# A change to a kernel

A Trainium2 kernel in raw Bass. Each change is traced through the code before it is run; then its result is given, and at the end why.

## The inputs

From the reference program:

~~~python
D_MODEL = 1024
BATCH = 1
SEQ = 512
DEPTH = 2
GRID_W = 64
CTX_LEN = 256
HEAD_DIM = 64
MIX_HALF = D_MODEL // 2
N_MOD = 9
D_FF = ((8 * D_MODEL // 3 + 127) // 128) * 128
EPS = 1e-6
ROPE_THETA = 10000.0
NEG = -1e30
N_EVEN = (DEPTH + 1) // 2
N_ODD = DEPTH // 2
A_HEADS = MIX_HALF // HEAD_DIM
A_KV_HEADS = A_HEADS // 4
WINDOW = 128
A_BLOCK = 128
A_W = A_HEADS * HEAD_DIM
A_KV = A_KV_HEADS * HEAD_DIM
B_GROUPS = MIX_HALF // HEAD_DIM
B_CHUNK = 128
B_W = B_GROUPS * HEAD_DIM
EVEN_SPLIT = [A_W, A_W + A_KV, A_W + 2 * A_KV, A_W + 2 * A_KV + B_W]
EVEN_IN = A_W + 2 * A_KV + 2 * B_W
EVEN_MIX = A_W + B_W
POOL_WINDOWS = (2, 4, 8, 16)
C_GROUPS = len(POOL_WINDOWS)
C_W = MIX_HALF
C_GROUP_W = C_W // C_GROUPS
D_HEADS = MIX_HALF // HEAD_DIM
D_W = D_HEADS * HEAD_DIM
NA_ROWS = 8
NA_COLS = 16
ODD_SPLIT = [C_W, C_W + D_W, C_W + 2 * D_W]
ODD_IN = C_W + 3 * D_W
ODD_MIX = C_W + D_W
DEPTH_2 = 1
HEAD_DIM_2 = 128
DN_HEADS = D_MODEL // 256
CONV_WIDTH = 4
CHUNK = 64
def setup_inputs(seed=0):
    out = dict(first_inputs(seed))
    for name, value in second_inputs(seed + 1).items():
        if name != "x":
            out[name + "_2"] = value
    return out
def setup_inputs(seed=0):
    import zlib
    import numpy as np
    out = dict(_drawn_inputs(seed))
    spreads = {}
    factors = {'ctx': 2.836,
     'a_q_gain': 8.0,
     'a_k_gain': 8.0,
     'a_sink': 8.0,
     'b_v_gain': 7.67,
     'b_bias': 3.44,
     'c_scale': 2.851,
     'd_q_gain': 8.0,
     'd_k_gain': 8.0,
     'd_rpb': 8.0,
     'norm_w_2': 5.685,
     'dn_dt_bias_2': 8.0,
     'dn_norm_w_2': 8.0,
     'q_norm_w_2': 8.0,
     'k_norm_w_2': 8.0}
    for name, (base, spread) in spreads.items():
        noise = np.random.default_rng([zlib.crc32(name.encode()), seed]).standard_normal(out[name].shape)
        drawn = base * np.exp(spread * noise) if base else spread * noise
        out[name] = jnp.asarray(drawn.astype(out[name].dtype))
    for name, factor in factors.items():
        out[name] = (out[name] * factor).astype(out[name].dtype)
    return out
~~~

## The kernel

This version passes the check below. Parts that the changes do not touch are left out, as marked.

~~~python
import concourse.bass as bass
from concourse import mybir
import math
import numpy as np
from contextlib import ExitStack
P = 128
D = 1024
KD = D // P
TX, TC = 512, 256
T = TX + TC
TZ = T + 2
ZROW = T + 64
# ... lines 13 to 26 left out
HF = TX - P
# ... lines 28 to 57 left out
        self.words = 2 * 512 if stage.name == "ada" else stage.chunks * P
# ... lines 59 to 115 left out
def build(nc, t):
# ... lines 117 to 123 left out
    with ctx:
# ... lines 125 to 129 left out
        def sb(name, at, shape, dt=f32):
            return nc.alloc_sbuf_tensor_at(name, [P] + list(shape), dt, offset=at)
        def words(*shape):
            return 4 * int(np.prod(shape))
# ... lines 134 to 155 left out
        ident = small("ident", [P])
        ones = small("ones", [P])
        sel64 = small("sel64", [38])
        sel128 = small("sel128", [38])
# ... lines 160 to 163 left out
        eps_c = small("eps_c", [4])
# ... lines 165 to 168 left out
        cols = small("cols", [64])
# ... lines 170 to 178 left out
        psum = ctx.enter_context(nc.psum_tensor("psum", [P, 4096], f32))
        assert place["at"] <= nc.sbuf_usable_end, place["at"]
        AQ, AK, BV, DQ, DK, CS, NW2, DNW, QN, KN, SINK, QS = 0, 1, 2, 6, 7, 8, 12, 20, 21, 24, 27, 43
# ... lines 182 to 235 left out
        o2 = R_AT + words(8, TX) + words(8, T)
        ovt = sb("ovt", o2, [6, 512])
        NEARLY = 3
        zl_early = sb("zl_early", o2, [NEARLY, ZROW], f32r)
        assert NEARLY * ZROW <= 6 * 512
        nbias = sb("nbias", o2 + words(6, 512), [2, 768])
        o3 = o2 + words(6, 512) + words(2, 768)
        od_pt = sb("od_pt", o3, [2, 512])
        PADP = TX + 16
        pa = sb("pa", o3, [3, PADP])
        wpool = sb("wpool", o3 + words(3, PADP), [4, P])
        orr = sb("orr", o3 + words(3, PADP) + words(4, P), [80])
        assert o3 + words(3, PADP) + words(4, P) + words(80) <= R_AT + words(23, T)
        assert 2 * 512 <= 3 * PADP
        od_s = sb("od_s", SCR_AT, [3, 512])
        UROW = TX + 64
        zuh = sb("zuh", R_AT + words(2 * NHID, T), [KD, UROW], f32r)
        zul = sb("zul", R_AT + words(NHID + 2, T), [KD, UROW], f32r)
        ztmp = sb("ztmp", R_AT + words(2, T), [2, T])
        assert KD * UROW <= (NHID - 2) * T and 2 * NHID * T + KD * UROW <= 23 * T
        osq = sb("osq", SCR_AT + words(2, T), [2, T])
        DW = TX + 4
        dn = sb("dn", R_AT, [12, DW])
        d2 = R_AT + words(12, DW)
        dz = sb("dz", d2, [4, TX])
        d3 = d2 + words(4, TX)
        names = ["vb", "kbe", "ke", "et", "lt", "at_", "tt", "uu", "xx", "uc", "wt", "vn", "qe"]
        dnbs = [{}, {}]
        for i, n_ in enumerate(names):
            dnbs[0][n_] = sb("dn0_" + n_, d3 + words(i, 512), [4, P])
        d4 = d3 + words(len(names), 512)
        state = sb("state", d4, [3, 4, P])
        d5 = d4 + words(3, 512)
        assert d5 <= R_AT + R_SIZE, (d5 - R_AT)
        dmask = sb("dmask", SCR_AT, [9, P])
        cacc = sb("cacc", SCR_AT + words(9, P), [2, TX])
        zhf = sb("zhf", ZH_AT, [KD, ZROW])
        zlf = sb("zlf", ZL_AT, [KD, ZROW])
        d6 = d5 + words(512)
        wconv = sb("wconv", d6, [12, 4])
        wba = sb("wba", d6 + words(48), [KD, NBA])
        wbah = sb("wbah", d6 + words(48 + 64), [KD, NBA], f32r)
        wbal = sb("wbal", d6 + words(48 + 128), [KD, NBA], f32r)
        assert d6 + words(48 + 192) <= R_AT + words(23, T)
        for i, n_ in enumerate(names):
            dnbs[1][n_] = sb("dn1_" + n_, H_AT + words(i, 512) if i < 12 else d5, [4, P])
        dsq = sb("dsq", d3, [2, TX])
        drr = sb("drr", d3 + words(2, TX), [2, TX])
        odnh = sb("odnh", R_AT, [4, TX], f32r)
        odnl = sb("odnl", R_AT + words(4, TX), [4, TX], f32r)
        sx = [sb("sx0", R_AT + words(4096), [9, TX]), sb("sx1", H_AT, [9, TX])]
        s2 = R_AT + words(4096 + 9 * TX)
        svt = sb("svt", s2, [3, 4, P])
        sw_s = sb("sw_s", s2 + words(12, P), [2, 768])
        sw_pt = sb("sw_pt", s2 + words(12, P) + words(2, 768), [2, 768])
        s3 = s2 + words(12, P) + words(4, 768)
        oswa = sb("oswa", s3, [4, TX])
# ... lines 293 to 299 stand in the diff
        osh = sb("osh", R_AT, [4, TX], f32r)
        osl = sb("osl", R_AT + words(4, TX), [4, TX], f32r)
        szt = sb("szt", R_AT + words(4096), [4, TX])
        gs = sb("gs", R_AT + words(6144), [8, TX])
        outb = sb("outb", R_AT + words(10240), [4, D])
        made = {}
        def S(name):
            if name not in made:
                made[name] = ctx.enter_context(nc.semaphore(name))
            return made[name]
        raw_loaded = [S(f"raw_loaded{c}") if c % 2 == 0 else S(f"ada_loaded{c}") for c in range(2 * NRAW)]
        w_hi, w_lo, tile_done, drained = S("w_hi"), S("w_lo"), S("tile_done"), S("drained")
        x_in = [S(f"inputs_loaded{a}") for a in range(3)]
        silu_done, gate_scaled = S("silu_done"), S("gate_scaled")
        mod_loaded, mod_read = x_in[:2], S("mod_read")
        f_made, snapped, f_read, f_gate, f_silu = [S(x) for x in
            ("weight_forms_made", "products_copied", "products_read", "gates_scaled", "gates_silu")]
        n_sd, NORM_OF_FFN = S("norm_sd"), [0, 2, 3, 5]
        def done(n, step=None):
            tile = TILES[n]
            return tile.p + (tile.steps if step is None else tile.order.index(step) + 1)
        DR, SILU, last_in, slot, banks = {}, {}, {}, 1, {}
        DUOS = []
        READS, COPIES = [0], [0]
        for tile in PROD:
            if isinstance(tile, Pair):
                s = tile.s = len(DUOS)
                DUOS.append(tile)
                read, copied = READS[s], COPIES[s]
                odd = (tile.stage.tiles - 1 - tile.k) % 2
                tile.waits = [[] for _ in range(UNITS)]
                if tile.first:
                    tile.banks, tile.sums_free = {0: 4, 1: 3, 2: 2, 3: 5, 4: 6, 6: 7, 5: 4}, banks.pop(0)
                    assert banks.pop(1) == tile.sums_free
                    tile.waits[5].append((snapped, copied + 1))
                    free = {2: (f_read, read + 1), 3: (f_read, read + 2), 5: (f_read, read + 3), 6: (f_read, read + 5),
                            7: (f_read, read + 6), 4: (f_gate, 3 * s + 2)}
                else:
                    a, b, c = (2, 3, 1) if odd else (4, 5, 0)
                    tile.banks = {0: a, 1: b, 2: a, 3: b, 4: a, 6: a, 5: c}
                    for step, sem, count in ((2, snapped, copied + 1), (3, snapped, copied + 2), (4, snapped, copied + 3),
                                             (6, f_read, read + 2)):
                        tile.waits[step].append((sem, count))
                    free = {a: (f_read, read + 4), b: (f_read, read + 1), c: (f_read, read + 3)}
                for step, bank in sorted(tile.banks.items()):
                    if bank in banks:
                        tile.waits[step].append(banks.pop(bank))
                banks.update(free)
                if tile.first:
                    banks[0] = banks[1] = (n_sd, NORM_OF_FFN[int(tile.stage.name[3])] + 1)
                READS.append(read + (7 if tile.first else 4))
                COPIES.append(copied + (1 if tile.first else 3))
                if not tile.first:
                    last_in[0] = free[c]
                    if odd:
                        last_in[1] = free[a]
                SILU[tile.n] = len(SILU) + 1
# ... lines 357 to 616 left out
        def act_tiles(act, stage, use=None):
# ... lines 618 to 692 left out
        def norm_scale(k):
            if k == 6:
                return lambda c, g: cols[:, NW2 + c:NW2 + c + 1]
# ... lines 696 to 753 left out
        def operand_lo(dve, k, c, scale, shifts=None):
# ... lines 755 to 843 left out
        def norm_sums(pe, k):
            if k == 0:
                pe.wait_ge(x_sq, 6)
                for a in range(T // P):
                    to = NPS[k] + zcol(a).start
                    last = nc.tensor.matmul(psum[:, to:to + P], ssx[:, a:a + 1].to_broadcast([P, P]), ident[:],
# ... lines 850 to 853 left out
            for g, s, e, a in norm_parts(k):
                for i in range(s, e, 256):
                    to = NPS[k] + a + i - s
                    last = nc.tensor.matmul(psum[:, to:to + 256], ones[:], scr[:, SQ_ALL, i:i + 256],
# ... lines 858 to 861 left out
        def norm_logs(act, k):
            act.wait_ge(n_sum, k + 1)
            at = norm_first(k)
            nc.scalar.activation(rf[:, at:T], psum[:, NPS[k] + at:NPS[k] + T], ACT.Ln,
                                 bias=eps_c[:, 0:1], scale=1.0 / D).then_inc(n_sd, 1)
        def norm_roots(act, k):
            at = norm_first(k)
            act.wait_ge(n_sd, k + 1)
            nc.scalar.activation(rf[:, at:T], rf[:, at:T], ACT.Exp, scale=-0.5).then_inc(n_r, 1)
# ... lines 871 to 886 left out
        def unnormed_hi(act, c):
            scale = norm_scale(5)(c, 0)
            if c == 0:
                act.wait_ge(mod_done, MOD_OF_NORM[5])
                layer, kind = NORM_SHIFT[5]
                nc.scalar.activation(zuh[:, :, TX:TX + 2], mod[:, layer, kind, :, 0:1].to_broadcast([P, KD, 2]), ACT.Copy).then_inc(shift_hi, 1)
            nc.scalar.activation(zuh[:, c, 0:TX], h[:, c, 0:TX], ACT.Copy, scale=scale).then_inc(n_hi, 1)
        def unnormed_lo(dve, c):
            scale = norm_scale(5)(c, 0)
            if c == 0:
                dve.wait_ge(shift_hi, shifts_before(5, 0))
                layer, kind = NORM_SHIFT[5]
                nc.vector.tensor_tensor(zul[:, :, TX:TX + 2], mod[:, layer, kind, :, 0:1].to_broadcast([P, KD, 2]), zuh[:, :, TX:TX + 2],
# ... lines 900 to 903 left out
        def normed_hi(act, c):
            layer, kind = NORM_SHIFT[5]
            act.wait_ge(n_t, c + 1)
            nc.scalar.activation(zh[:, c, TC:T], ztmp[:, c % 2, 0:TX], ACT.Identity,
                                 bias=mod[:, layer, kind, c, 0:1], scale=1.0).then_inc(n_hi, 1)
# ... lines 909 to 986 left out
        def formed_act(act, f, up, pairs):
            for k, n in enumerate(up.n):
# ... lines 989 to 1022 left out
                nc.scalar.activation(fgate[:, 1, 0:HF], fgate[:, 1, 0:HF], ACT.Silu,
                                     bias=fgate[:, 1, HF:HF + 1]).then_inc(f_silu, 1)
# ... lines 1025 to 1028 left out
                nc.scalar.activation(fgate[:, 0, 0:TC], fgate[:, 0, 0:TC], ACT.Silu, bias=fgate[:, 0, HF + 1:FW])
                nc.scalar.activation(fgate[:, 0, TC:HF], fgate[:, 0, TC:HF], ACT.Silu,
                                     bias=fgate[:, 0, HF:HF + 1]).then_inc(silu_done, 1)
# ... lines 1032 to 1199 left out
        def ffn_act(act, f):
            k, layer, s = NORM_OF_FFN[f], f // 2, 2 * (f % 2)
            for up, down, pairs in ffn_parts(f):
                def silu(n, j):
# ... lines 1204 to 1212 left out
                    if f == 3 and TILES[n].unnormed:
                        act.wait_ge(gate_scaled, NJ + j // 2 + 1)
                        last = nc.scalar.activation(to[:, 0:TX], to[:, 0:TX], ACT.Silu, bias=gshift[:, j // 2 % 2, 0:1])
# ... lines 1216 to 1218 left out
                    else:
                        act.wait_ge(gate_scaled, pairs + j // 2 + 1)
                        for g, _, _, a in up.parts:
                            part = to[:, a:a + (TX, TC)[g]]
                            last = nc.scalar.activation(part, part, ACT.Silu,
                                                        bias=gshift[:, j // 2 % 2, g:g + 1])
# ... lines 1225 to 1290 left out
        def bc(ap, shape):
            return ap.unsqueeze(2).to_broadcast(shape)
        def mid(ap, n):
            return ap.unsqueeze(1).to_broadcast([P, n, ap.shape[-1]])
        chain = {}
        def link(eng, name, ins):
            chain[name] = chain.get(name, 0) + 1
            ins.then_inc(S(name + "_chain"), 1)
            eng.wait_ge(S(name + "_chain"), chain[name])
# ... lines 1300 to 1302 left out
        first_loads = [(csc, "csc"), (ident, "c_ident")]
        first_in = S("first_loaded")
        const_loads = [(ones, "c_ones"), (sel64, "c_sel64"), (sel128, "c_sel128"), (perm_a, "c_perm_a"),
                       (eps_c, "c_eps"), (ngain, "ngain"),
                       (cols, "cols"), (adab, "adab")]
# ... lines 1308 to 1367 left out
        def ada_columns(pe, b):
            pe.wait_ge(ada_row, b + 1)
            for i in range(4):
                m = ADA_ACC + b % 2 * 512 + i * 2
                last = nc.tensor.matmul(psum[:, m:m + 2], adarow[:, b % 2, i * P:(i + 1) * P], sel128[:, 20:22],
# ... lines 1373 to 1398 left out
        def start_pe(pe):
            pe.wait_ge(first_in, 16 * len(first_loads))
            for a in range(6):
# ... lines 1402 to 1404 left out
                for c in range(KD):
                    last = nc.tensor.transpose(psum[:, a % 2 * 1024 + c * P:a % 2 * 1024 + (c + 1) * P],
                                               xin[:, a, c * P:(c + 1) * P], ident[:])
# ... lines 1408 to 1470 left out
        def token_sums(c, squares, pick):
            for g in range(4):
                r = slice(32 * g, 32 * g + 32)
                last = nc.tensor.matmul(psum[r, c:c + pick.shape[-1]], squares[:, r], pick, start=True, stop=True)
            return last
# ... lines 1476 to 1480 left out
        class Group:
# ... lines 1482 to 1490 left out
            def factors(self, it, a):
                return self.rr[:, 0, it.at + a:it.at + a + 1].to_broadcast([P, P])
# ... lines 1493 to 1501 left out
        def head_sums(pe, gr, i):
            it = gr.items[i]
            pe.wait_ge(hn_sq, it.k + 1)
            for a in range(it.tokens // P):
                c = gr.sums + it.at + a
                last = token_sums(c, gr.sq[:, it.k % 2, a * P:(a + 1) * P], sel128[:, 18:19])
            last.then_inc(hn_mm, 1)
        def head_spread(pe, gr, i):
# ... lines 1510 to 1513 left out
            for a in range(it.tokens // P):
                last = nc.tensor.matmul(spread_at(gr, it)[:, a * P:(a + 1) * P], gr.factors(it, a), ident[:],
                                        start=True, stop=True)
            last.then_inc(hn_bc, 1)
        def heads_pe(pe, name, fill=None):
# ... lines 1519 to 1531 left out
        def head_roots(act, gr):
            act.wait_ge(hn_mm, gr.items[-1].k + 1)
            nc.scalar.activation(gr.rr[:, 0, 0:gr.total], psum[:, gr.sums:gr.sums + gr.total], ACT.Sqrt,
                                 bias=eps_c[:, 0:1], scale=gr.mean).then_inc(hn_sd, 1)
# ... lines 1536 to 1551 left out
        def heads_dve(dve, name, fill=None):
# ... lines 1553 to 1564 left out
        group("dn_o", [Item(dn[:, m, 4:DW], TX, cols[:, DNW:DNW + 1]) for m in range(4)], 1.0 / P, dsq, drr)
# ... lines 1566 to 1586 left out
        def att_pe(pe, name, fill):
            us = units[name]
            for i in range(len(us) + 2):
# ... lines 1590 to 1596 left out
                if 1 <= i < len(us) + 1:
# ... lines 1598 to 1601 left out
                    for j in range(len(u.vals)):
                        last = nc.tensor.transpose(psum[:, PT0 + j * P:PT0 + (j + 1) * P],
                                                   u.probs(j * P, P), ident[:])
# ... lines 1605 to 1615 left out
        def att_act(act, name, fill):
            us = units[name]
            for i in range(len(us) + 2):
# ... lines 1619 to 1625 left out
                if i < len(us):
# ... lines 1627 to 1629 left out
                    nc.scalar.activation(u.probs(0, w), u.probs(0, w), ACT.Exp, bias=nmx[:, k:k + 1],
# ... lines 1631 to 1754 left out
        def item_sums(pe, row, at, pick, sem, sq):
            for a in range(6):
                c = E_SUM + at + a * pick.shape[-1]
                last = token_sums(c, sq[:, a * P:(a + 1) * P], pick)
# ... lines 1759 to 1778 left out
        def qk_root(act, i):
            act.wait_ge(e_sum, i + 1)
            if i < 2:
                nc.scalar.activation(er[:, 6 * i:6 * i + 6], psum[:, E_SUM + 6 * i:E_SUM + 6 * i + 6], ACT.Sqrt,
                                     bias=eps_c[:, 0:1], scale=1.0 / 64).then_inc(e_root, 1)
            else:
                c = 12 * i - 12
                nc.scalar.activation(er[:, c:c + 12], psum[:, E_SUM + c:E_SUM + c + 12], ACT.Sqrt,
                                     bias=eps_c[:, 2:3], scale=1.0).then_inc(e_root, 1)
# ... lines 1788 to 1795 left out
        def k_spread(pe, i):
# ... lines 1797 to 1799 left out
            for a in range(6):
                last = nc.tensor.matmul(psum[:, E_SPR + a * P:E_SPR + (a + 1) * P],
                                        er[:, 6 * i + a:6 * i + a + 1].to_broadcast([P, P]), ident[:],
                                        start=True, stop=True)
            last.then_inc(e_spr, 1)
        def k_norm(dve, i):
            dve.wait_ge(e_spr, i + 1)
            nc.vector.scalar_tensor_tensor(ev[:, KROW + i, :], ev[:, KROW + i, :], cols[:, AK:AK + 1],
# ... lines 1808 to 1821 left out
        def rope(dve, j):
# ... lines 1823 to 1831 left out
            else:
                gain = cols[:, AQ:AQ + 1]
# ... lines 1834 to 1845 left out
        def beside_act(act, run, i, count):
# ... lines 1847 to 1868 left out
            if i in VV_GAIN:
                k = VV_GAIN[i]
                nc.scalar.activation(row(k), row(k), ACT.Copy, scale=cols[:, BV + k:BV + k + 1]).then_inc(v_gained, 1)
            if i == VV_ROOT:
                act.wait_ge(v_sum, 4)
                nc.scalar.activation(vr[:], psum[:, E_SUM + 64:E_SUM + 112], ACT.Sqrt,
                                     bias=eps_c[:, 0:1], scale=1.0 / 64).then_inc(e_root, 1)
# ... lines 1876 to 1896 left out
        def vv_rows_pe(pe, a):
# ... lines 1898 to 1901 left out
            for m in range(4):
                last = nc.tensor.transpose(psum[:, E_MIX + m * P:E_MIX + (m + 1) * P],
                                           ev[:, VVROW + m, a * P:(a + 1) * P], ident[:])
            last.then_inc(vv_tr, 1)
        def vv_rows_dve(dve, a):
# ... lines 1907 to 1910 left out
            nc.vector.tensor_tensor(by_head(vvt[:, a, :]), by_head(psum[:, E_MIX:E_MIX + 512]),
                                    r.unsqueeze(3).to_broadcast([P, 4, 2, 64]), ALU.mult).then_inc(vv_cp, 1)
# ... lines 1913 to 1949 left out
        def even_pe(pe):
# ... lines 1951 to 1962 left out
            for turn in range(EV_TURNS):
# ... lines 1964 to 1967 left out
                if turn == 1:
                    pe.wait_ge(e_kn, 2)
                    for a in range(6):
                        last = nc.tensor.transpose(psum[:, E_VT + a * P:E_VT + (a + 1) * P],
                                                   ev[:, VROW, a * P:(a + 1) * P], ident[:])
# ... lines 1973 to 1987 left out
            def score(i):
# ... lines 1989 to 1996 left out
                for (k_hi, k_lo), c, w in u.keys:
# ... lines 1998 to 2000 left out
                    for at, m in masks:
                        last = nc.tensor.matmul(u.scores(at, P), ident[:], ev_mask[:, m:m + P], start=False,
                                                stop=(at, m) == masks[-1])
                last.then_inc(at_qk, 1)
            def transposes(i):
# ... lines 2006 to 2009 left out
                for j in range(len(u.vals)):
                    last = nc.tensor.transpose(psum[:, E_PT + j * P:E_PT + (j + 1) * P],
                                               u.probs()[:, j * P:(j + 1) * P], ident[:])
                last.then_inc(at_t, 1)
            def values(i):
# ... lines 2015 to 2025 left out
                for u in pair:
                    last = nc.tensor.matmul(psum[u.r, E_INV:E_INV + P], rinv[:, u.k:u.k + 1].to_broadcast([P, 64]),
                                            ident[:], start=True, stop=True)
# ... lines 2029 to 2053 left out
        def even_act(act):
# ... lines 2055 to 2078 left out
            for i in range(NE + 2):
                if i < NE:
                    u = EUNITS[i]
                    act.wait_ge(at_s, i + 1)
                    nc.scalar.activation(u.probs(), u.scores(u.c0, u.w), ACT.Exp, bias=nmx[:, u.k:u.k + 1],
                                         scale=er[:, u.factor:u.factor + 1],
                                         accum_out=rsum[:, u.k:u.k + 1]).then_inc(at_e, 1)
                    nc.scalar.activation(esink[:, u.k:u.k + 1], cols[:, SINK + u.hd:SINK + u.hd + 1], ACT.Exp,
                                         bias=nmx[:, u.k:u.k + 1]).then_inc(at_sink, 1)
# ... lines 2088 to 2105 left out
        def even_dve(dve):
            def along(n, k):
                if k == 2:
                    dve.wait_ge(n_r, 2)
                    nc.vector.tensor_scalar(permqe[:], perm_a[:], cols[:, AQ:AQ + 1], None, ALU.mult).then_inc(e_perm, 1)
                    link(dve, "dve", nc.vector.tensor_scalar(nsinks[:], cols[:, SINK:SINK + 8], -1.0, None, ALU.mult))
# ... lines 2112 to 2195 left out
        class OddUnit:
            def __init__(self, i):
# ... lines 2198 to 2203 left out
                if self.n < 3:
                    at, self.bias = self.n * P, nbias[:, self.hd % 2, 0:512]
                    self.keys = [(k[:, at:at + 256], 0, 256), (k[:, TX:T], 256, 256)]
                    tiles = (self.n, self.n + 1, 4, 5)
                else:
                    self.bias = nbias[:, self.hd % 2, 256:768]
# ... lines 2210 to 2279 left out
        def pool_copy(act, g):
            act.wait_ge(pool_mm, g + 1)
            nc.scalar.activation(h[:, 2 * g:2 * g + 2, TX:T], psum[:, POOL_AT[g]:POOL_AT[g] + TX]
                                 .rearrange("p (a n) -> p a n", a=2), ACT.Copy,
                                 scale=cols[:, CS + g:CS + g + 1]).then_inc(pool_cp, 1)
# ... lines 2285 to 2289 left out
        def q_sum(pe, m):
            pe.wait_ge(o_sq, m + 1)
            for n in range(4):
                c = O_AUX + 8 * m + 2 * n
                last = token_sums(c, query_tile(osq[:, m % 2, 0:TX], n), sel64[:, 18:20])
# ... lines 2295 to 2301 left out
        def k_sum(pe, m):
# ... lines 2303 to 2307 left out
            for a in range(6):
                c = O_AUX + 2 * a
                last = token_sums(c, osq[:, m % 2, a * P:(a + 1) * P], sel64[:, 18:20])
# ... lines 2311 to 2313 left out
        def od_root(act, k):
# ... lines 2315 to 2318 left out
            nc.scalar.activation(f, psum[:, O_AUX:O_AUX + f.shape[-1]], ACT.Sqrt,
                                 bias=eps_c[:, 0:1], scale=1.0 / 64).then_inc(o_factors, 1)
# ... lines 2321 to 2323 left out
        def k_repeat(act, m):
            act.wait_ge(o_factors, factors(m + 1))
            nc.scalar.activation(osq[:, m % 2, :].rearrange("p (n d) -> p n d", n=12),
                                 od_factors(m + 1).unsqueeze(2).to_broadcast([P, 12, 64]),
                                 ACT.Copy).then_inc(o_rep, 1)
        SPANS = ((0, 4), (4, 6))
        def odd_spread(pe, m, part):
# ... lines 2331 to 2334 left out
            for a in range(first, end):
                c = O_AUX + (a - first) * P
                last = nc.tensor.matmul(psum[:, c:c + P], osq[:, m % 2, a * P:(a + 1) * P], ident[:],
                                        start=True, stop=True)
            last.then_inc(o_spr, 1)
        def odd_k_norm(dve, m, part):
# ... lines 2341 to 2343 left out
            nc.vector.scalar_tensor_tensor(k, k, cols[:, DK:DK + 1], psum[:, O_AUX:O_AUX + (end - first) * P],
                                           ALU.mult, ALU.mult).then_inc(o_kn, 1)
        def v_turn(pe, m, part):
# ... lines 2347 to 2352 left out
            for a in range(first, end):
                c = O_AUX + (a - first) * P
                last = nc.tensor.transpose(psum[:, c:c + P], okv[:, 4 + m, a * P:(a + 1) * P], ident[:])
# ... lines 2356 to 2386 left out
        def odd_pe(pe):
# ... lines 2388 to 2430 left out
            def transposes(i):
# ... lines 2432 to 2435 left out
                for j in range(4):
                    last = nc.tensor.transpose(psum[:, O_PT + j * P:O_PT + (j + 1) * P],
                                               u.probs()[:, j * P:(j + 1) * P], ident[:])
# ... lines 2439 to 2485 left out
        def odd_act(act):
# ... lines 2487 to 2510 left out
            for i in range(NO + 3):
                if i < NO:
                    u = OUNITS[i]
                    act.wait_ge(at_s, u.u + 1)
                    nc.scalar.activation(u.probs(), u.probs(), ACT.Exp, bias=nmx[:, u.k:u.k + 1],
# ... lines 2516 to 2558 left out
        def odd_dve(dve):
            link(dve, "dve", nc.vector.tensor_scalar(cols[:, DK:DK + 1], cols[:, DK:DK + 1], cols[:, DQ:DQ + 1], 0.125,
# ... lines 2561 to 2616 left out
            def scale_scores(u):
# ... lines 2618 to 2623 left out
                link(dve, "dve", nc.vector.scalar_tensor_tensor(u.probs(), u.scores(), u.scale, u.bias,
# ... lines 2625 to 2734 left out
        def bank(b, n=512):
# ... lines 2736 to 2767 left out
        def dn_head_pe(pe, a):
# ... lines 2769 to 2775 left out
            for hd in range(4):
                for r in CHUNKS:
                    nc.tensor.matmul(bank4(BET)[r, hd, 64:128], buf["xx"][:, hd, C], CUM[:, r], start=True, stop=True)
                for r in CHUNKS:
                    last = nc.tensor.matmul(bank4(BET)[r, hd, C], buf["uc"][:, hd, C], ident[:, r],
# ... lines 2781 to 2793 left out
            for hd in range(4):
                nc.tensor.transpose(bank4(KT)[:, hd], dn[:, 4 + hd, tok], ident[:])
                last = nc.tensor.transpose(bank4(VT)[:, hd], dn[:, 8 + hd, tok], ident[:])
            last.then_inc(dp.sem, 1)
        def dn_invert_pe(pe, pair):
            w = waiter(pe)
            for a in pair:
# ... lines 2801 to 2803 left out
                for hd in range(4):
                    for r in CHUNKS:
                        last = nc.tensor.matmul(bank4(ROW + a % 2)[r, hd, C], dnbs[a % 2]["uu"][r, hd, C], ident[r, r],
# ... lines 2807 to 2903 left out
        def dn_pair_act(act, pair, fill):
# ... lines 2905 to 2911 left out
            for a in pair:
                buf, sm = dnbs[a % 2], SM + 3 * (a % 2)
                w(dd, "dl", a)
                nc.scalar.activation(dncol[:, sm + 1, 0:4], dncol[:, sm, 0:4], ACT.Exp)
                run(dncol[:, sm + 1, 4:8], dncol[:, sm, 8:12], ACT.Exp)
# ... lines 2917 to 2919 left out
                run(buf["wt"][:], bank4(ROW), ACT.Exp)
                w(dd, "et", a)
                run(buf["et"][:, :, C], buf["et"][:, :, C], ACT.Exp)
# ... lines 2923 to 3017 left out
        def dn_pe(pe):
# ... lines 3019 to 3027 left out
            def fill(count):
                along_pe(pe, run, count)
# ... lines 3030 to 3037 left out
            for a in range(4):
                last = nc.tensor.transpose(psum[:, BA0 + a * NBA:BA0 + (a + 1) * NBA],
                                           drr[0:NBA, 1, a * P:(a + 1) * P], ident[0:NBA, 0:NBA])
# ... lines 3041 to 3058 left out
        def dn_act(act):
# ... lines 3060 to 3081 left out
            def fill(count):
                along_act(act, run, count, lambda s, k: None)
# ... lines 3084 to 3092 left out
            link(act, "act", nc.scalar.activation(dncol[:, SPE, :], dncol[:, SPM, :], ACT.Exp))
            nc.scalar.activation(dncol[:, EAL, 0:4], cols[:, ALOG:ALOG + 4], ACT.Exp)
            nc.scalar.activation(dncol[:, SPE, :], dncol[:, SPE, :], ACT.Ln, bias=eps_c[:, 1:2]).then_inc(sp_s, 1)
# ... lines 3096 to 3118 left out
        def dn_dve(dve):
# ... lines 3120 to 3130 left out
                    ins = nc.vector.scalar_tensor_tensor(c, dn[:, m, 1 + j:1 + j + TX], wconv[:, m, j:j + 1], c,
                                                         ALU.mult, ALU.add)
                    if j < 3:
                        link(dve, "dve", ins)
                ins.then_inc(conv_d, 1)
            drain_to(dve, DI, dn, lead=4, norm=6, then=conv)
            dve.wait_ge(ba_w, 1)
            nc.vector.tensor_tensor(wbal[:], wba[:], wbah[:], ALU.subtract).then_inc(ba_w, 1)
            qk = groups["dn_qk"]
            def norm_two(n, k):
                if k == 0:
                    head_reciprocals(dve, qk)
                else:
                    head_norm(dve, qk, 2 * k - 2)
                    head_norm(dve, qk, 2 * k - 1)
            drain_to(dve, DZ, dz, then=norm_two)
            run = Along(GD)
            def fill(count):
                along_dve(dve, run, count, drain_gate(dve))
            dve.wait_ge(ba_rows, 1)
            nc.vector.tensor_tensor(drr[0:NBA, 1, :], psum[0:NBA, BAR:BAR + TX], rf[0:NBA, TC:T],
                                    ALU.mult).then_inc(ba_cp, 1)
            heads_dve(dve, "dn_qk")
            dve.wait_ge(ba_mm, 1)
            ba = psum[:, BA0:BA0 + 4 * NBA].rearrange("p (a n) -> p a n", a=4)
            row = lambda r: dncol[:, r, :].rearrange("p (a n) -> p a n", a=4)
            dve.wait_ge(sp_s, 1)
            link(dve, "dve", nc.vector.tensor_tensor(row(SPX), ba[:, :, 4:8], mid(cols[:, DTB:DTB + 4], 4), ALU.add))
            link(dve, "dve", nc.vector.tensor_scalar(dncol[:, NAB, :], dncol[:, SPX, :], -1.0, None, ALU.mult))
            nc.vector.tensor_tensor(dncol[:, SPM, :], dncol[:, SPX, :], dncol[:, NAB, :], ALU.min).then_inc(sp_d, 1)
            link(dve, "dve", nc.vector.tensor_scalar(dncol[:, SPX, :], dncol[:, SPX, :], 0.0, -1.0, ALU.max, ALU.mult))
            dve.wait_ge(sp_s, 2)
            link(dve, "dve", nc.vector.tensor_tensor(dncol[:, SPX, :], dncol[:, SPX, :], dncol[:, SPE, :], ALU.subtract))
            nc.vector.memset(state[:, 0], 0.0).then_inc(s_zero, 1)
            ins = nc.vector.tensor_tensor(row(GG), row(SPX), mid(dncol[:, EAL, 0:4], 4), ALU.mult)
            ins.then_inc(gates_d, 1)
            dve.wait_ge(gates_d, 1)
            dve.wait_ge(s_zero, 1)
            dve.wait_ge(dmask_loaded, 32)
            fill(GATES0)
            dve.wait_ge(x_out, 16)
            for buf in dnbs:
                nc.vector.memset(buf["at_"][:], 0.0)
            for pair in PAIRS:
                dn_pair_dve(dve, pair, fill)
            fill(OUT1)
            dve.wait_ge(da.sem, da.at(3, "o"))
            heads_dve(dve, "dn_o", lambda: fill(OUT0))
            after_heads(dve, "dn_o")
            dve.wait_ge(z_silu, 1)
            nc.vector.tensor_tensor(dz[:], dz[:], dn[:, 0:4, 4:DW], ALU.mult).then_inc(dn_fin, 1)
            finish(run, fill)
            dve.wait_ge(dn_hi, 1)
            nc.vector.tensor_tensor(odnl[:], dz[:], odnh[:], ALU.subtract).then_inc(dn_lo, 1)
            dve.wait_ge(dn_lo, 1)
        sw_loaded, SW_IN = consts, DN_IN + 32
        svt_tr, svt_cp = S("swv_transposed"), S("swv_copied")
# ... lines 3188 to 3194 stand in the diff
        GATE_FILLS = (5, 5, 5, 5, 4, 2)
        def att_fills(name):
            return GATE_FILLS if name == "swa3" else ATT_FILLS
        def order(ap):
            return ap.rearrange("p (i j b) -> p b j i", j=4, b=4)
        def blocks(ap):
            return ap.rearrange("p (b j i) -> p b j i", b=4, j=4)
        def sw_units(hd):
            us = []
            x = sx[hd % 2]
            for b in range(4):
                s = slice(b * P, (b + 1) * P)
                keys = [(x[:, 0, s], x[:, 3, :], 0, TX), (x[:, 1, s], x[:, 4, s], TX, P),
                        (x[:, 2, s], x[:, 5, s], TX + P, P)]
                near = smask[:, 3 - b:7 - b, :].rearrange("p a n -> p (a n)")
                scale = [swr[:, hd % 2, 4 * g + b:4 * g + b + 1] for g in range(3)]
                sg = [(0, TX, near, scale[0]), (TX, P, smask[:, 7, :], scale[1]),
                      (TX + P, P, smask[:, 8, :], scale[2])]
                out = oswa[:, hd, :].rearrange("p (i j b) -> p b j i", j=4, b=4)[:, b]
                us.append(Unit(keys=keys, segs=sg, s=sw_s, pt=sw_pt, out=out,
                               vals=[svt[:, 0, a, :] for a in range(4)] + [svt[:, 1, b, :], svt[:, 2, b, :]]))
            return us
        for hd in range(4):
            add_units(f"swa{hd}", sw_units(hd))
        TURN_AT = {("q", 0): 0, ("q", 1): 1, ("q", 2): 2, ("k", 0): 3, ("k", 1): 4, ("k", 2): 5}
        def swa_pool(pool):
            pool.wait_ge(dn_lo, 1)
            pool.dma_start(smask[:], t["c_smask"]).then_inc(sw_loaded, 16)
            pool.dma_start(ropeb[:], t["c_ropeb"]).then_inc(sw_loaded, 16)
            for hd in range(4):
                for r, (kind, m) in enumerate(TURN_AT):
                    if kind == "q":
                        pool.wait_ge(drained, DR[SW[hd].n[m]])
                    else:
                        pool.wait_ge(sw_kn, 3 * hd + m + 1)
                    i = 6 * hd + r
                    if i >= 2:
                        pool.wait_ge(sw_rope_done, i - 1)
                    x = sx[hd % 2][:, m if kind == "q" else 3 + m, :]
                    for to, of in ((0, HALF), (HALF, 0)):
                        pool.dma_start(swapped[to:to + HALF, r % 2, :], x[of:of + HALF, :])\
                            .then_inc(sw_swapped[r % 2], 16)
            pool.wait_ge(at_o, NU_ODD + 16)
            pool.dma_start(h[:, :, 0:TX], scratch).then_inc(x_out, 16)
        def sw_sums(pe, hd, m):
            if m == 0 and hd:
                pe.wait_ge(sw_log, hd)
            pe.wait_ge(sw_sq, 3 * hd + m + 1)
            for a in range(4):
                c = SW_SUMS + 4 * m + a
                last = token_sums(c, swsq[:, m % 2, a * P:(a + 1) * P], sel128[:, 18:19])
            last.then_inc(sw_sum, 1)
        def sw_square(act, hd, m):
            i = 3 * hd + m
            act.wait_ge(drained, DR[SW[hd].n[m]])
            if i >= 2:
                act.wait_ge(sw_sum, i - 1)
            nc.scalar.activation(swsq[:, m % 2, :], sx[hd % 2][:, m, :], ACT.Square).then_inc(sw_sq, 1)
        def k_squared(i):
            return sw_flat[:, i * TX:(i + 1) * TX]
        def sw_k_squares(act, hd):
            act.wait_ge(at_o, NU_ODD + 4 * hd)
            for i in range(3):
                act.wait_ge(drained, DR[SW[hd].n[3 + i]])
# ... lines 3259 to 3279 stand in the diff
                                    ALU.mult).then_inc(drained, 1)
        def sw_rope(dve, hd, r, m):
            i = 6 * hd + r
            x, cos, sin = sx[hd % 2][:, m, :], ropeb[:, 0, :], ropeb[0:2 * HALF, 1, :]
            turned = swapped[0:2 * HALF, r % 2, :]
            dve.wait_ge(sw_swapped[r % 2], 64 + 32 * (i // 2 + 1))
            if i:
                dve.wait_ge(sw_rope_done, i)
            if m < 3:
                nc.vector.scalar_tensor_tensor(turned, turned, cols[0:2 * HALF, QS + m:QS + m + 1], sin,
                                               ALU.mult, ALU.mult)
                gain = cols[:, QN + m:QN + m + 1]
                link(dve, "dve", nc.vector.scalar_tensor_tensor(x, x, gain, cos, ALU.mult, ALU.mult))
            else:
                nc.vector.tensor_tensor(turned, turned, sin, ALU.mult)
                link(dve, "dve", nc.vector.tensor_tensor(x, x, cos, ALU.mult))
            nc.vector.tensor_tensor(x[0:2 * HALF], x[0:2 * HALF], turned, ALU.add).then_inc(sw_rope_done, 1)
        def next_stages(hd):
            return (SW[hd + 1],) if hd < 3 else (SZ, BD)
        def swa_pe(pe):
            def sums_behind(s, k):
                if s in SW and 2 <= k <= 4:
                    sw_sums(pe, SW.index(s), k - 2)
            products(pe, SW[0], zh, zl, then=lambda k: sums_behind(SW[0], k))
            for hd in range(4):
                run = Along(*next_stages(hd))
                def fill(count):
                    along_pe(pe, run, count, sums_behind)
                x = sx[hd % 2]
                pe.wait_ge(at_o, NU_ODD + 4 * hd)
                for g in range(3):
                    pe.wait_ge(drained, DR[SW[hd].n[6 + g]])
                    if hd + g:
                        pe.wait_ge(svt_cp, 3 * hd + g)
                    for a in range(4):
                        last = nc.tensor.transpose(psum[:, SW_VT + a * P:SW_VT + (a + 1) * P],
                                                   x[:, 6 + g, a * P:(a + 1) * P], ident[:])
                    last.then_inc(svt_tr, 1)
                    sw_k_sum(pe, hd, g)
# ... lines 3319 to 3324 stand in the diff
                finish(run, fill)
        def swa_act(act):
            def use(s, k):
                if s in SW and k < 3:
                    sw_square(act, SW.index(s), k)
            def along_first(n, k):
                if k == 0:
                    act.wait_ge(drained, all_drained(GD))
                    for b in (zhf, zlf):
                        nc.scalar.activation(b[:, :, 0:TC], b[:, :, 0:TC], ACT.Sigmoid).then_inc(g_sig, 1)
                use(SW[0], k)
            act_tiles(act, SW[0], along_first)
            for hd in range(4):
                run = Along(*next_stages(hd))
                def fill(count):
                    along_act(act, run, count, use)
                sw_k_squares(act, hd)
                sw_q_log(act, hd)
                for g in range(3):
                    act.wait_ge(svt_tr, 3 * hd + g + 1)
# ... lines 3345 to 3351 stand in the diff
                finish(run, fill)
        def swa_dve(dve):
            def drain(s, k):
                n = s.n[k]
                if s is BD:
                    dve.wait_ge(g_sig, 2)
                    dve.wait_ge(tile_done, done(n))
                    nc.vector.tensor_tensor(gate_room(k), halves(acc(n, 0, TX)), gate_room(k),
                                            ALU.mult).then_inc(drained, 1)
                elif s is SZ:
                    dve.wait_ge(tile_done, done(n))
                    nc.vector.tensor_tensor(szt[:, k, :], acc(n, 0, TX), rf[:, TC:T], ALU.mult).then_inc(drained, 1)
                else:
                    sw_drain(dve, SW.index(s), n, k)
            dve_tiles(dve, SW[0], lambda n, k: drain(SW[0], k))
            for hd in range(4):
                run = Along(*next_stages(hd))
                def fill(count):
                    along_dve(dve, run, count, drain)
                dve.wait_ge(sw_loaded, SW_IN)
                dve.wait_ge(drained, all_drained(SW[hd]))
# ... lines 3373 to 3379 stand in the diff
                        dve.wait_ge(sw_kn, 3 * hd + i + 1)
                    sw_rope(dve, hd, TURN_AT[kind, i], i if kind == "q" else 3 + i)
                for g in range(3):
                    fill(VT_FILL)
                    drain_late(run, drain)
                    rope("q", g)
                for i in range(8):
                    fill(ROPE_FILL)
                    if i < 3:
                        k_norm(i)
                    if 2 <= i < 5:
                        drain_late(run, drain)
                        rope("k", i - 2)
                dve.wait_ge(sw_qr, hd + 1)
                att_dve(dve, f"swa{hd}", fill, lambda: drain_late(run, drain))
                finish(run, fill)
        sz_m, os_hi, os_lo, mg_d, mg_hi, mg_lo, o_tr, o_cp, o_st = [S(x) for x in
            ("sw_gated", "sw_hi", "sw_lo", "merged", "merged_hi", "merged_lo",
             "out_transposed", "out_copied", "out_stored")]
        def row_bank(half, a):
            return 1024 + (4 * half + a) % 6 * 512
        def tail_pe(pe):
            products(pe, GS, zh, zl)
            pe.wait_ge(os_lo, 1)
            products(pe, BS, osh, osl)
            def transpose_chunk(c):
                pe.wait_ge(drained, DR[OU.n[c]])
                if c == 4:
                    pe.wait_ge(o_cp, 4)
                for a in range(4):
                    to = row_bank(c // 4, a) + c % 4 * P
                    last = nc.tensor.transpose(psum[:, to:to + P], h[:, c, a * P:(a + 1) * P], ident[:])
                    if c % 4 == 3:
                        last.then_inc(o_tr, 1)
            def chunks_before(k):
                if k == 2:
                    transpose_chunk(0)
                transpose_chunk(k - 1)
            products(pe, OU, zh, zl, ready=lambda q: pe.wait_ge(mg_lo, q + 1), then=chunks_before)
            transpose_chunk(KD - 1)
        def tail_act(act):
            act.wait_ge(drained, all_drained(SZ))
            nc.scalar.activation(szt[:], szt[:], ACT.Silu).then_inc(sz_silu, 1)
            def sigmoid_of(n, k):
                if k == 1:
                    act.wait_ge(sz_m, 1)
                    nc.scalar.activation(osh[:], oswa[:], ACT.Copy).then_inc(os_hi, 1)
                act.wait_ge(drained, DR[n])
                nc.scalar.activation(gs[:, k], gs[:, k], ACT.Sigmoid).then_inc(gs_sig, 1)
            act_tiles(act, GS, sigmoid_of)
            def upper(c):
                act.wait_ge(mg_d, c + 1)
                nc.scalar.activation(zh[:, c, TC:T], gs[:, c, :], ACT.Copy).then_inc(mg_hi, 1)
            act_tiles(act, BS, lambda n, k: upper(k - 1) if k else None)
            upper(KD - 1)
            def copy_rows(half):
                for a in range(4):
# ... lines 3437 to 3551 left out
def shape_constants():
    f = np.float32
    i = np.arange(P)
    c = {"c_ident": np.eye(P, dtype=f), "c_ones": np.ones((P, P), f)}
# ... lines 3556 to 3610 left out
def lay_out(inp):
# ... lines 3612 to 3665 left out
    cols = [np.tile(f["a_q_gain"][0], 2)[:, None], np.tile(f["a_k_gain"][0], 2)[:, None],
# ... lines 3667 to 3671 left out
    c = np.concatenate(cols, 1)
    a["cols"] = np.ascontiguousarray(np.concatenate([c, np.zeros((P, 64 - c.shape[1]), np.float32)], 1))
# ... lines 3674 to 3685 left out
~~~

## The check

Each version is built for the chip and then run in the instruction-level simulator with its race detector on. The run must end, and the outputs must be finite and agree with the reference within bounds. A version can fail by a data race, a semaphore race, a deadlock, NaN or inf, wrong values, a read of memory that it has not written, or a refusal by the build. The simulator fills memory that was never written with NaN and refuses most reads of bytes that still belong to an earlier tile.

## Change 1, to the kernel above

~~~diff
--- before.py
+++ after.py
@@ -293,7 +293,7 @@
         s4 = s3 + words(4, TX)
         swapped = sb("swapped", s4, [2, TX])
         swsq = sb("swsq", s4 + words(2, TX), [2, TX])
-        swr = sb("swr", s4 + words(4, TX), [2, 12])
+        swr = sb("swr", s4 + words(4, TX), [2, 24])
         assert s4 + words(4, TX) + words(48) <= R_AT + words(23, T)
         smask = sb("smask", SCR_AT, [9, P])
         ropeb = sb("ropeb", SCR_AT + words(9, P), [2, TX])
@@ -3188,7 +3188,7 @@
         sw_sq, sw_sum, sw_log, sw_qr, sw_ksq, sw_ksum, sw_kr, sw_kn, sw_rope_done = [S("swa_" + x) for x in
             ("q_sq", "q_sum", "q_log", "q_r", "k_sq", "k_sum", "k_r", "k_normed", "roped")]
         sw_swapped = nb_in
-        SW_SUMS, SW_KSUM, SW_VT = 3584, (1024, 1536, 2048), 3072
+        SW_SUMS, SW_KSPR, SW_VT = 3584, (1024, 1536, 2048), 3072
         sw_flat = sw_s.rearrange("p a n -> p (a n)")
         HALF = 16
         VT_FILL, ROPE_FILL, ATT_FILLS = 2, 4, (9, 7, 5, 5, 4, 4)
@@ -3259,21 +3259,28 @@
                 nc.scalar.activation(k_squared(i), sx[hd % 2][:, 3 + i, :], ACT.Square).then_inc(sw_ksq, 1)
         def sw_k_sum(pe, hd, i):
             pe.wait_ge(sw_ksq, 3 * hd + i + 1)
-            nc.tensor.matmul(psum[:, SW_KSUM[i]:SW_KSUM[i] + TX], ones[:], k_squared(i),
-                             start=True, stop=True).then_inc(sw_ksum, 1)
+            for a in range(4):
+                c = SW_SUMS + 12 + 4 * i + a
+                last = token_sums(c, k_squared(i)[:, a * P:(a + 1) * P], sel128[:, 18:19])
+            last.then_inc(sw_ksum, 1)
+        def sw_k_spread(pe, hd):
+            pe.wait_ge(sw_qr, hd + 1)
+            for i in range(3):
+                for a in range(4):
+                    c, f = SW_KSPR[i] + a * P, 12 + 4 * i + a
+                    last = nc.tensor.transpose(psum[:, c:c + P], swr[:, hd % 2, f:f + 1].to_broadcast([P, P]),
+                                               ident[:])
+                last.then_inc(sw_kr, 1)
         def sw_q_log(act, hd):
             act.wait_ge(sw_sum, 3 * hd + 3)
-            nc.scalar.activation(swr[:, hd % 2, :], psum[:, SW_SUMS:SW_SUMS + 12], ACT.Ln,
+            nc.scalar.activation(swr[:, hd % 2, 0:12], psum[:, SW_SUMS:SW_SUMS + 12], ACT.Ln,
                                  bias=eps_c[:, 3:4], scale=1.0).then_inc(sw_log, 1)
-        def sw_k_factors(act, hd):
-            for i in range(3):
-                act.wait_ge(sw_ksum, 3 * hd + i + 1)
-                link(act, "act", nc.scalar.activation(k_squared(i), psum[:, SW_KSUM[i]:SW_KSUM[i] + TX], ACT.Ln,
-                                                      bias=eps_c[:, 0:1], scale=1.0 / P))
+        def sw_factors(act, hd):
+            act.wait_ge(sw_ksum, 3 * hd + 3)
+            link(act, "act", nc.scalar.activation(swr[:, hd % 2, 12:24], psum[:, SW_SUMS + 12:SW_SUMS + 24], ACT.Ln,
+                                                  bias=eps_c[:, 0:1], scale=1.0 / P))
             act.wait_ge(sw_log, hd + 1)
             nc.scalar.activation(swr[:, hd % 2, :], swr[:, hd % 2, :], ACT.Exp, scale=-0.5).then_inc(sw_qr, 1)
-            for i in range(3):
-                nc.scalar.activation(k_squared(i), k_squared(i), ACT.Exp, scale=-0.5).then_inc(sw_kr, 1)
         def sw_drain(dve, hd, n, m):
             dve.wait_ge(tile_done, done(n))
             nc.vector.tensor_tensor(blocks(sx[hd % 2][:, m, :]), order(acc(n, 0, TX)), order(rf[:, TC:T]),
@@ -3319,6 +3326,8 @@
                     fill(VT_FILL)
                 for i in range(8):
                     fill(ROPE_FILL)
+                    if i == 0:
+                        sw_k_spread(pe, hd)
                 pe.wait_ge(sw_rope_done, 6 * hd + 6)
                 pe.wait_ge(svt_cp, 3 * hd + 3)
                 att_pe(pe, f"swa{hd}", fill)
@@ -3345,7 +3354,7 @@
                     nc.scalar.activation(svt[:, g], psum[:, SW_VT:SW_VT + TX].rearrange("p (a n) -> p a n", a=4),
                                          ACT.Copy).then_inc(svt_cp, 1)
                     fill(VT_FILL)
-                sw_k_factors(act, hd)
+                sw_factors(act, hd)
                 for i in range(8):
                     fill(ROPE_FILL)
                 att_act(act, f"swa{hd}", fill)
@@ -3373,7 +3382,8 @@
                 def k_norm(i):
                     k = sx[hd % 2][:, 3 + i, :]
                     dve.wait_ge(sw_kr, 3 * hd + i + 1)
-                    nc.vector.scalar_tensor_tensor(k, k, cols[:, KN + i:KN + i + 1], k_squared(i),
+                    nc.vector.scalar_tensor_tensor(k, k, cols[:, KN + i:KN + i + 1],
+                                                   psum[:, SW_KSPR[i]:SW_KSPR[i] + TX],
                                                    ALU.mult, ALU.mult).then_inc(sw_kn, 1)
                 def rope(kind, i):
                     if kind == "k":
~~~

### Trace

1. The diff, hunk by hunk.
 - `swr` grows from `[2, 12]` to `[2, 24]` words per partition.
 - `SW_KSUM` becomes `SW_KSPR`, still (1024, 1536, 2048), PSUM banks 2, 3, 4.
 - `sw_k_sum` writes bank 7, columns `SW_SUMS + 12 + 4*i + a`, and still increments `sw_ksum`.
 - `sw_k_spread` is new on TensorE: it waits on `sw_qr`, reads `swr`, writes banks 2 to 4 and increments `sw_kr`.
 - `sw_q_log` writes only `swr[..., 0:12]`. `sw_factors` replaces `sw_k_factors`: it reads bank 7 columns 12 to 23 and takes Exp over 24 columns.
 - `swa_pe` calls the spread at `i == 0`; `swa_act` calls `sw_factors`.
 - `k_norm` reads PSUM instead of `k_squared(i)`.

2. Space. `[2, 24]` is 48 words, and the assert already reserves `words(48)` after `words(4, TX)`. The neighbours `smask` and `ropeb` lie at `SCR_AT`. The space question closes.

3. Values. For i=0, a=0 the sum goes to column 3596; for i=2, a=3 to 3607. `token_sums` writes 32 partitions at a time with one column, start and stop set, so nothing accumulates across the bank. `head_sums` uses the same `sel128[:, 18:19]` pick under `gr.mean` for an ordinary mean of squares over 128, and `dn_o` passes 1.0/P there; `scale=1.0 / P` with `eps_c[:, 0:1]` matches. The Exp of -0.5 times the Ln gives the reciprocal root.

4. Is the spread legal and the right way round? `transpose` gives in.T, so out[p, j] = factor of token j for every p. Its fp32 input is a step-0 column, as `head_spread` gives its matmul, and the output is fp32 in PSUM. Four 128-column blocks fill one bank. `k_norm` has one tensor input in PSUM, `k` in SBUF and a `[P, 1]` scalar in SBUF. VectorE may read PSUM, so this closes.

5. Who writes `swr` before the Exp? Columns 0:12 come from `sw_q_log`, waited for by `act.wait_ge(sw_log, hd + 1)`. Columns 12:24 come from the linked Ln, whose chain wait precedes the Exp. The spread waits `sw_qr` ≥ hd+1, posted by that Exp. Units still read indices 4g+b, at most 11. No unwritten column is read.

6. `k_squared` lies in `sw_s`. TensorE now reads it in `sw_k_sum`. `att_dve`, the user of `sw_s`, comes after `dve.wait_ge(sw_qr, hd + 1)`, and `sw_qr` follows `sw_ksum` ≥ 3hd+3. The removed DVE reads need no further guard.

7. Banks 2 to 4. The spread follows `pe.wait_ge(at_o, NU_ODD + 4 * hd)`, so the earlier head's units are past. For hd=0 the `sw_kr` counts 1, 2, 3 meet `k_norm(0..2)`, and for hd=3 counts 10, 11, 12. The next scores are issued after `sw_rope_done` ≥ 6hd+6. The k ropes wait on the swaps, which wait on `sw_kn`, so the k_norm reads are finished. This closes.

8. Could the spread deadlock? Fills are 3*2 + 8*4 + 34 = 72 units, which fits nine tiles of eight steps. TensorE reaches the spread after 10 units; VectorE reaches `k_norm(0)` after 10 as well. `sw_factors` comes after 6 units on ScalarE and needs the three k sums, issued earlier on TensorE, and `sw_log`, posted by the Ln issued earlier on ScalarE. The bodies of `drain_late` and `along_dve` are left out, but at unit 10 the second tile has only started. No printed cycle appears.

9. Does the next head's `sw_sums` write bank 7 while `sw_factors` reads it? Those sums are called for tiles 2 to 4, unit 16 or later by the count above. The spread at unit 10 has already waited for `sw_qr`, hence for the Ln that reads bank 7. The next head's `sw_k_sum` also lies behind that wait. Closed by TensorE program order.

10. Does `sw_q_log` meet `sw_k_sum` in bank 7? Before, the k sums had banks 2 to 4. Now, on ScalarE, the order is Square 0, Square 1, Square 2 (each posting `sw_ksq`), then `sw_q_log`, which reads 3584 to 3595. TensorE's `sw_k_sum(pe, hd, 0)` waits only for `sw_ksq` ≥ 3hd+1, the first Square. For hd=0: `sw_ksq` = 1 releases the 16 matmuls into 3596 to 3599, while the Ln at 3584 waits for `sw_sum` ≥ 3, posted earlier on TensorE.

11. Is there another wait between these two? For g=1, `svt_cp` ≥ 3hd+1 is posted by a ScalarE copy issued after `sw_q_log`; ScalarE is a strict FIFO by the Trainium skill's TensorE page, and the two activations read PSUM in turn, so later k sums are better guarded. For g=0 at hd=0 the test `if hd + g` is false. At hd=1, `svt_cp` ≥ 3 concerns the previous head. `drained` for tile 6 is posted by `sw_drain`, which waits on `tile_done` alone. `sw_log` ≥ hd+1, this head's Ln, is not waited for before `sw_k_sum`. Nothing printed orders the pair.

12. Does a disjoint column matter? The Trainium skill's PSUM page says a TensorE write and a ScalarE read in the same bank and quadrant collide even at disjoint columns. The four groups write all four quadrants, and the Ln reads all 128 partitions. In time, the first k sum is released while Squares 1 and 2 run, with the Ln directly behind them, so an overlap is plausible in every head.

13. Weighing. Arithmetic, space, counts and the spread's hand-over all trace clean. The one open place is bank 7: the first `sw_k_sum` of each head against `sw_q_log`, unordered on the printed lines. Bytes are disjoint, so a detector that judged bytes only would let it through. The forecast is a PSUM bank conflict reported as a data race.

Verdict before the run: it fails with a data race (chance of passing: 39 in 100).

### Result

The version failed with a data race.

~~~text
PsumBankConflict: PSUM bank conflict (core 0): PE WRITE(psum) and the earlier Activation READ(psum) both use PSUM bank 7, partitions 0-31, and nothing orders them: the earlier instruction is Activation instruction #1762 and engine PE is only synchronized with Activation instructions through #1759.
Prior Instruction I-5901 : ACT Activation wait:S[swa_q_sum]>=3 out=[dt.float32@swr_186_set:[[48, 128], [1, 12]]] in=[dt.float32@psum_set+3584:[[4096, 128], [1, 12]], dt.float32@eps_c_68_set+3:[[4, 128], [1, 1]], 1, 0] func=ActivationFunctionType.Ln  update:S[swa_q_log]++1
Current Instruction I-32685 :  PE Matmult wait:S[swa_k_sq]>=1 out=[dt.float32@psum_set+3596:[[4096, 32], [1, 1]]] in=[dt.float32@sel128_63_set+18:[[38, 128], [1, 1]], dt.float32@sw_s_181_set:[[1536, 128], [1, 32]]] start_tensor_calc=True stop_tensor_calc=True tile_size=(128, 32) tile_position=(0, 0) 
~~~

## Trying a fix

Steps 10 to 12 found this: the message's PE Matmult, released by `swa_k_sq` >= 1 into column 3596, meets the Activation Ln that reads twelve columns from 3584 and posts `swa_q_log`. TensorE is synchronized only through #1759, not #1762, so `sw_k_sum` must wait for that Ln.

~~~diff
--- before.py
+++ after.py
@@ -3259,4 +3259,6 @@
                 nc.scalar.activation(k_squared(i), sx[hd % 2][:, 3 + i, :], ACT.Square).then_inc(sw_ksq, 1)
         def sw_k_sum(pe, hd, i):
+            if i == 0:
+                pe.wait_ge(sw_log, hd + 1)
             pe.wait_ge(sw_ksq, 3 * hd + i + 1)
             for a in range(4):
~~~

The wait puts every head's k sums behind its query Ln; TensorE order covers i = 1 and 2. That Ln needs only squares and sums already issued on TensorE, so no cycle appears, and the next `sw_log` increment follows a later TensorE sum. `sw_factors` reads bank 7 before `sw_k_spread` passes `sw_qr`. The remaining risk is a hidden fault in the spread's transpose of a step-0 column, or in left-out users of banks 2 to 4. Chance of passing: 85 in 100.

The patched version passed the check.

The run confirms the cause: with the wait on `sw_log` the bank conflict is gone, and nothing else in the version fails the check; the patched version was not run on a chip. It cures the fault and keeps the whole change. What it gives up is the freedom of each head's first k sum, and of the fill behind it, to start beside Squares 1 and 2 and the Ln. The forecast's doubts about the spread's transpose and banks 2 to 4 did not come true in the simulator. Its line that the Ln needs only squares and sums already issued leaves something out: on ScalarE the Ln also stands behind the head's three k Squares, which wait on `at_o` and on `drained` for tiles 3 to 5. TensorE has itself passed the same `at_o` wait, and the `drained` wait for tile 6, before `sw_k_sum`, and the run shows no deadlock.

## Why change 1 failed

The deciding rule is the Trainium skill's PSUM page: different engines must be kept apart by bank and quadrant, not by address. Before the change the k sums went to banks 2, 3 and 4 and not to bank 7, so the missing order against `sw_q_log` did no harm.

A chip would be harmed whenever the two overlap: that page measures `PSUM_COLLISION` and wrong read data for a matmul write against a ScalarE read. Whether they overlap in time here was not run.

The trace in hindsight. The forecast before the first run was right. Step 10 decided it, and steps 11 and 12 completed it by excluding other waits and applying the bank rule.

Step 8's count of 72 units holds for heads 0 to 2 only: `att_fills` gives `swa3` the `GATE_FILLS`, which sum to 26 and not 34, so head 3 fills 64 units, and its next stages are `SZ` and `BD`.

Step 8 rested on left-out bodies of `drain_late` and `along_dve`. Steps 7 and 9 closed without the left-out banks of the tiles that the fills run. The patched version differs from the failing one by a single wait and passed, so in the simulator it settles the doubts about values, about the banks of the spread, and about a deadlock. Step 13's doubt about a detector that judged only bytes is settled too: it judges by bank.

To carry over. When a change moves an access into a PSUM bank and quadrant that another engine also reads or writes, look for waits that order the two accesses, even if the columns are disjoint. Check which instruction posts the awaited count: here the Square that released the matmul was issued before the conflicting read.
